# A change to a kernel

A Trainium2 kernel in raw Bass. Each change is traced through the code before it is run; then its result is given, and at the end why.

## The inputs

From the reference program:

~~~python
D_MODEL = 1024
BATCH = 1
SEQ = 256
DEPTH = 1
HEAD_DIM = 64
DIL_GROUPS = ((128, 1), (512, 4), (2048, 16))
A_HEADS_PER_GROUP = 4
A_HEADS = A_HEADS_PER_GROUP * len(DIL_GROUPS)
A_OUT = A_HEADS_PER_GROUP * HEAD_DIM
B_HEADS = 4
B_V_DIM = 2 * HEAD_DIM
B_OUT = B_HEADS * B_V_DIM
C_HEADS = 4
C_OUT = C_HEADS * HEAD_DIM
IDX_HEADS = 8
IDX_DIM = 64
TOPK_MAX = 256
D_FF = 2816
NUM_BUCKETS = 32
MAX_DISTANCE = 2048
BIAS_HEADS = A_HEADS + B_HEADS + C_HEADS
Q_BLOCK = 128
RMS_EPS = 1e-6
A_QKV_COLS = 3 * A_HEADS * HEAD_DIM
B_QK_COLS = 4 * B_HEADS * HEAD_DIM
B_V_COLS = B_HEADS * B_V_DIM
C_COLS = C_HEADS * HEAD_DIM + 2 * HEAD_DIM
IDX_COLS = IDX_HEADS * IDX_DIM + IDX_DIM + IDX_HEADS
GATE_COLS = 3 * D_MODEL
N_IN = A_QKV_COLS + B_QK_COLS + B_V_COLS + C_COLS + IDX_COLS + GATE_COLS
CTX_LEN = 256
GRID_W = 64
HY_WIDTH = 512
HY_BANDS = 16
HY_EMB = 2 * HY_BANDS + 1
HY_FILTER_ORDER = 64
HY_DECAY_TARGET = 1e-2
HY_DECAY_SHORT = 0.3
HY_DECAY_LONG = 1.5
def setup_inputs(seed=0):
    out = dict(first_inputs(seed))
    for name, value in second_inputs(seed + 1).items():
        if name != "x":
            out[name + "_2"] = value
    return out
def setup_inputs(seed=0):
    import zlib
    import numpy as np
    out = dict(_drawn_inputs(seed))
    spreads = {}
    factors = {'diff_lambda': 3.464,
     'hy_conv_b_2': 3.187,
     'hy_ffn_b1_2': 4.201,
     'hy_ffn_b2_2': 2.736,
     'hy_freq_2': 7.518,
     'rw_ln_b_2': 7.163}
    for name, (base, spread) in spreads.items():
        noise = np.random.default_rng([zlib.crc32(name.encode()), seed]).standard_normal(out[name].shape)
        drawn = base * np.exp(spread * noise) if base else spread * noise
        out[name] = jnp.asarray(drawn.astype(out[name].dtype))
    for name, factor in factors.items():
        out[name] = (out[name] * factor).astype(out[name].dtype)
    return out
~~~

## The kernel

This version passes the check below. Parts that the changes do not touch are left out, as marked.

~~~python
import math
from contextlib import ExitStack
import concourse.bass as bass
import numpy as np
from concourse import mybir
P = 128
T = 256
TT = T // P
D = 1024
KC = D // P
D_FF = 2816
FC = D_FF // P
# ... lines 13 to 15 left out
A_HEADS, B_HEADS, C_HEADS, IDX_HEADS = 12, 4, 4, 8
# ... lines 17 to 34 left out
AX_X = mybir.AxisListType.X
AX_XY = mybir.AxisListType.XY
# ... lines 37 to 42 stand in the diff
    def mark(self, name):
        self.first[name] = len(self.src)
# ... lines 45 to 56 left out
VEC_A = ["ffn1_norm", "mix_norm", "ffn2_norm", "norm1_pre_2", "norm2_pre_2", "c_2", "c_ctx_2", "mod_b_2",
         "diff_out_norm", "qk_gain"]
VEC_A_ROWS = [8, 8, 8, 8, 8, 8, 8, 48, 1, 6]
# ... lines 60 to 62 left out
ROW_A = {n: sum(VEC_A_ROWS[:i]) for i, n in enumerate(VEC_A)}
# ... lines 64 to 66 left out
class Sems:
    def __init__(self, nc, ctx, phase):
        self.nc, self.ctx, self.phase, self.made = nc, ctx, phase, {}
        ctx.callback(self.clear)
# ... lines 71 to 78 left out
class Chain:
    def __init__(self, eng, sem):
        self.eng, self.sem, self.n = eng, sem, 0
# ... lines 82 to 92 left out
def load_tiles(g, sp, upto):
    st = g.stream
    while g.issued < min(upto, len(st.src)):
        i = g.issued
        if i >= R:
            sp.wait_ge(g.tiles_split, i - R + 1)
        n, src = st.src[i]
# ... lines 100 to 102 left out
        sp.dma_start(dst, src).then_inc(g.tile_loaded[i % R], 16)
        g.issued += 1
def wait_tile(g, eng, i):
    eng.wait_ge(g.tile_loaded[i % R], 16 * (i // R + 1))
# ... lines 107 to 130 stand in the diff
    for k, i in enumerate(tiles):
        split(i)
        if k >= 2:
            after(k - 2)
    for k in range(max(0, len(tiles) - 2), len(tiles)):
        after(k)
# ... lines 137 to 140 left out
def rms_transposed(g, nc, S, src, dst, gain, shift):
# ... lines 142 to 147 left out
    def dve(eng, ch):
# ... lines 149 to 152 left out
        for t in range(TT):
            nc.vector.tensor_scalar(xn[:, t], src[:, t], ss[:, 4 + t:5 + t], None, ALU.mult).then_inc(S["normed"], 1)
        for q in range(4):
# ... lines 156 to 164 left out
            ins.then_inc(S["xt"], 1)
# ... lines 166 to 179 left out
class Normed:
    def __init__(self, nc, g, S, src, xn, j):
        self.nc, self.g, self.S, self.src, self.xn, self.j = nc, g, S, src, xn, j
# ... lines 183 to 195 left out
    def pool(self, pool):
        pool.wait_ge(self.S["n_inverse"], 1)
        for t in range(TT):
            self.nc.gpsimd.tensor_scalar(self.xn[:, t], self.src[:, t], self.g.ss[:, 6 + t:7 + t], None, ALU.mult
                                         ).then_inc(self.S["normed"], 1)
# ... lines 201 to 219 left out
    def act_hi(self, act, q):
        act.wait_ge(self.S["n_scaled"], q + 1)
        self.nc.scalar.copy(self.place(0, q), self.g.xquarter[:]).then_inc(self.S["n_hi"], 1)
    def dve_lo(self, dve, q):
        dve.wait_ge(self.S["n_hi"], q + 1)
        self.nc.vector.tensor_tensor(self.place(1, q), self.g.xquarter[:], self.place(0, q).bitcast(F32), ALU.subtract
# ... lines 226 to 233 stand in the diff
        return (self.g.ps[:, 4 + q, k * P:k * P + P], self.gain[:, kk:kk + 1],
                self.pair[0][:, kk, P * t:P * t + P], self.pair[1][:, kk, P * t:P * t + P])
# ... lines 236 to 241 left out
    def pe_half(self, pe, half):
# ... lines 243 to 270 stand in the diff
        nc.vector.reciprocal(g.ss[:, 6:8], g.ss[:, 4:6]).then_inc(S["rstd"], 1)
def setup_phase(nc, g, I):
    with ExitStack() as ctx:
        S = Sems(nc, ctx, "setup")
# ... lines 275 to 279 left out
        lamv = ctx.enter_context(nc.sbuf_tensor("lam_rows", [P, 4 * HD + 8], F32))
        n_rows = 16 * (len(VEC_A) + len(VEC_B) + 1 + 6 + 2)
        block = ctx.enter_context(nc.Block(no_gpsimd_drain=True))
# ... lines 283 to 310 left out
        def _(sp):
            sp.dma_start(g.ident[:], I["k_ident"]).then_inc(S["ident"], 16)
            put_rows(sp, VEC_B, VEC_B_ROWS, ROW_B, 1)
            sp.dma_start(g.x[:], I["x"].rearrange("b (t p) d -> p (b t) d", p=P)).then_inc(S["x"], 16)
            load_tiles(g, sp, 2)
            load_tiles(g, sp, R)
            sp.dma_start(g.causal[:], I["k_causal"]).then_inc(g.bias_stored, 16)
            sp.wait_ge(S["x"], 16)
            sp.wait_ge(S["dbias"], 1)
            sp.dma_start(g.bias_dram, dbias[:]).then_inc(g.bias_stored, 16)
        @block.tensor
        def _(pe):
            pe.wait_ge(S["ident"], 16)
            pe.wait_ge(S["rows"], n_rows)
            nc.tensor.transpose(g.ps[:, 0, 0:NA], rows[0:NA, 0, :], g.ident[0:NA, 0:NA])
            for h in range(2):
                nc.tensor.transpose(g.ps[:, 3, 12 * h:12 * h + 12], paired(wide[:])[:, 0, h], g.ident[0:12, 0:12])
            nc.tensor.transpose(g.ps[:, 1, 0:NB], rows[0:NB, 1, :], g.ident[0:NB, 0:NB]).then_inc(S["cols"], 1)
            pe.wait_ge(S["buckets"], 48)
            nc.tensor.matmul(g.ps[0:BIAS_HEADS, 2, 0:DIST], buckets[:, 0:BIAS_HEADS], buckets[:, BIAS_HEADS:],
                             start=True, stop=True).then_inc(S["bias_ps"], 1)
        @block.vector
        def _(dve):
# ... lines 334 to 343 left out
            pair = lamv[:, 0:256].rearrange("p (a b e) -> p a b e", a=2, b=2)
            ch(nc.vector.tensor_tensor(pair[:, :, 0, :], pair[:, :, 0, :], pair[:, :, 1, :], ALU.mult))
            nc.vector.tensor_reduce(lamv[:, 256:258], pair[:, :, 0, :], AX_X, ALU.add).then_inc(S["lamsum"], 1)
            dve.wait_ge(S["lamexp"], 1)
# ... lines 348 to 353 stand in the diff
        side = beside(S, ctx, name) if beside else None
        late = [ctx.enter_context(nc.sbuf_tensor(f"{name}_late_{part}", [P, LATE, T], F32R)) for part in ("hi", "lo")]
# ... lines 356 to 369 stand in the diff
        def hidden(m):
# ... lines 371 to 375 left out
        def _(sp):
            if side:
                side.start_loads(sp)
                for k in range(2 * pairs):
                    load_tiles(g, sp, first + k + R + 1)
                    side.load(sp, k)
                side.load_context(sp)
            load_tiles(g, sp, down0 + pairs + R)
            if side:
                side.store(sp)
# ... lines 386 to 448 left out
        def _(pool):
            if side:
                side.pool_start(pool)
            pool.wait_ge(S["rstd_copied"], 1)
            for m in range(pairs):
                if side and m == 5:
                    side.pool(pool)
                pool.wait_ge(S["silu"], m + 1)
                nc.gpsimd.tensor_tensor(both(silu[:, m % 2]), both(silu[:, m % 2]), per_token(rstd), ALU.mult).then_inc(S["weighed"], 1)
            if side:
                side.normed.pool(pool)
# ... lines 460 to 494 left out
class Gates:
    def __init__(self, nc, g, S, pr, parts, i0, n):
        self.nc, self.g, self.S, self.pr, self.parts, self.i0, self.n = nc, g, S, pr, parts, i0, n
# ... lines 498 to 505 left out
        ring, (hi, lo) = self.weights(q)
# ... lines 507 to 512 left out
        ring, (hi, lo) = self.weights(q)
# ... lines 514 to 516 left out
    def pe(self, pe, q):
        pe.wait_ge(*self.sem_of("gate_lo", self.g.tiles_split, q))
# ... lines 519 to 528 left out
    def copy_out(self, act, m):
# ... lines 530 to 543 left out
def mixer_phase(nc, g):
    with ExitStack() as ctx:
        S = Sems(nc, ctx, "mix")
        def sb(name, shape):
            return ctx.enter_context(nc.sbuf_tensor(name, shape, F32))
        pr = sb("proj", [P, TT, N_IN])
        ps = g.ps
        in0 = g.stream.first["w_in"]
        n_all = g.stream.first["w_branch_a"] - in0
# ... lines 553 to 560 stand in the diff
            def _(sp):
                load_tiles(g, sp, in0 + n_in + R)
            @block.tensor
            def _(pe):
                entry.pe(pe)
                for k in range(n_in):
                    if k >= 4:
                        pe.wait_ge(S1["copied"], k - 3)
                    column_product(nc, g, pe, in0 + k, ps[:, k % 4, :], entry if k == 0 else None)
            def copy_out(k):
# ... lines 571 to 574 left out
            def _(act):
                entry.act(act)
                act.wait_ge(S1["rstd"], 1)
                def copy(k):
                    wait_used(g, act, in0 + k)
                    dst, src = copy_out(k)
                    for t in range(TT):
                        ins = nc.scalar.activation(dst[:, t], src[:, t], ACT.Copy, scale=g.ss[:, 6 + t:7 + t])
                    ins.then_inc(S1["copied"], 1)
                with_splits(lambda i: split_hi(nc, g, act, i) if i >= in0 + 2 else None, tiles, copy)
            @block.vector
            def _(dve):
                entry.dve(dve)
                for i in tiles[2:]:
                    split_lo(nc, g, dve, i)
        mixer_attention(nc, g, pr, in0 + n_in, n_all - n_in)
        mixer_out(nc, g, pr)
def mixer_attention(nc, g, pr, gate0, n_gates):
    with ExitStack() as ctx:
        S = Sems(nc, ctx, "att")
# ... lines 595 to 599 left out
        parts = [ctx.enter_context(nc.sbuf_tensor(f"gate_{part}", [P, 2, WT // 4], F32R)) for part in ("whi", "wlo")]
# ... lines 601 to 610 left out
            def _(sp):
                skew = bass.AP(tensor=g.bias_dram.tensor, offset=0, ap=[[1, P], [DIST, BIAS_HEADS], [1, T]])
                sp.wait_ge(g.bias_stored, 32)
                sp.dma_start(g.bias[:], skew).then_inc(S1["skewed"], 16)
                sp.dma_start(flip[:], g.I["k_flip"]).then_inc(S1["skewed"], 16)
                load_tiles(g, sp, gate0 + 2 + R)
# ... lines 617 to 656 left out
            def _(pool):
                gates.lo(pool, 0)
                gates.lo(pool, 1)
                pool.wait_ge(S1["inverse"], 1)
                for n in (1, 3, 5):
                    nc.gpsimd.tensor_tensor(*scaled(n), ALU.mult).then_inc(S1["unit1"], 1)
                    if n == 1:
                        gates.lo(pool, 2)
                        gates.lo(pool, 3)
                for w in range(4, 10):
                    gates.lo(pool, w)
# ... lines 668 to 734 left out
def index_scores(nc, g, pr, qt, score, gates):
    with ExitStack() as ctx:
        S = Sems(nc, ctx, "idx")
# ... lines 738 to 742 left out
        block = ctx.enter_context(nc.Block(no_gpsimd_drain=True))
        pairs = [(t, m) for t in range(TT) for m in range(IDX_HEADS // 2)]
        @block.sync
        def _(sp):
            load_tiles(g, sp, gates.i0 + 3 + R)
        @block.gpsimd
        def _(pool):
            for w in range(10, 14):
                gates.lo(pool, w)
        @block.tensor
        def _(pe):
            for i, (t, m) in enumerate(pairs):
                nk = causal_keys(t)[0]
                if i >= 2:
                    pe.wait_ge(S["relu"], i - 1)
                for u in range(2):
                    lo = HD * u
                    mm = nc.tensor.matmul(ps[:, 2 * (i % 2) + u, 0:nk], qt[lo:lo + HD, QI + m, P * t:P * t + P],
                                          qt[lo:lo + HD, QI + 4, 0:nk], start=True, stop=True)
                mm.then_inc(S["raw"], 1)
                if i in (1, 2, 5, 7):
                    gates.pe(pe, {1: 8, 2: 9, 5: 10, 7: 11}[i])
        @block.scalar
        def _(act):
            gates.copy_out(act, 1)
            for i, (t, m) in enumerate(pairs):
                nk = causal_keys(t)[0]
                if i in (3, 4, 7):
                    gates.hi(act, {3: 10, 4: 11, 7: 12}[i])
                act.wait_ge(S["raw"], i + 1)
                if i >= 2:
                    act.wait_ge(S["added"], 2 * (i - 1))
                b = 2 * (i % 2)
                nc.scalar.activation(relu[:, i % 2, :, 0:nk], ps[:, b:b + 2, 0:nk], ACT.Relu, scale=HD ** -0.5).then_inc(S["relu"], 1)
            gates.hi(act, 13)
# ... lines 778 to 797 left out
    src = sc if r == 0 else wk
# ... lines 799 to 818 left out
        S = Sems(nc, ctx, "sm")
# ... lines 820 to 830 left out
        block = ctx.enter_context(nc.Block(no_gpsimd_drain=True))
# ... lines 832 to 853 left out
        def _(sp):
            load_tiles(g, sp, gates.i0 + gates.n + R)
        @block.gpsimd
        def _(pool):
            for w in range(14, 4 * gates.n):
                gates.lo(pool, w)
# ... lines 860 to 1034 left out
def column_product(nc, g, pe, i, bank, entry=None):
# ... lines 1036 to 1051 left out
def turn_rows(nc, g, pe, S, src, dst_name, n, bank0=0):
# ... lines 1053 to 1066 left out
def turned_hi(nc, g, act, S, pair, dst_name, n, bank0=0):
    for q in range(TT * n // 4):
        act.wait_ge(S[dst_name + "_turned"], q + 1)
        nc.scalar.copy(*turned_place(g, pair[0], q, n, bank0)).then_inc(S[dst_name + "_hi"], 1)
def turned_lo(nc, g, dve, S, pair, dst_name, n, bank0=0):
    for q in range(TT * n // 4):
        dve.wait_ge(S[dst_name + "_hi"], q + 1)
        lo, src = turned_place(g, pair[1], q, n, bank0)
        hi = turned_place(g, pair[0], q, n, bank0)[0]
        nc.vector.tensor_tensor(lo, src, hi.bitcast(F32), ALU.subtract).then_inc(S[dst_name], 1)
def mixer_out(nc, g, pr):
    with ExitStack() as ctx:
        S = Sems(nc, ctx, "mo")
# ... lines 1080 to 1086 stand in the diff
        br0 = g.stream.first["w_branch_a"]
        out0 = g.stream.first["w_out"]
        a, c, b0, b1 = range(br0, br0 + 4)
        block = ctx.enter_context(nc.Block(no_gpsimd_drain=True))
        def turned_o(part, q):
            x = g.xt2[part][:, :, P * (q % 2):P * (q % 2) + P]
# ... lines 1093 to 1103 left out
        def _(sp):
            load_tiles(g, sp, out0 + 4 + R)
        @block.scalar
        def _(act):
            def hi_o(q):
# ... lines 1109 to 1112 left out
                else:
                    nc.scalar.copy(dst, from_).then_inc(S["ot_hi"], 1)
# ... lines 1115 to 1118 left out
            def hi_y(q):
                act.wait_ge(S["yt_turned"], q + 1)
                nc.scalar.copy(*turned_y(0, q)).then_inc(S["yt_hi"], 1)
# ... lines 1122 to 1136 left out
            split_hi(nc, g, act, out0)
            hi_y(0)
            hi_y(1)
            split_hi(nc, g, act, out0 + 1)
            hi_y(2)
# ... lines 1142 to 1147 stand in the diff
                pool.wait_ge(S["gated"], 3 + t)
                nc.gpsimd.tensor_tensor(y[:, t], y[:, t], tmp[:, t], ALU.add).then_inc(S["y_ac"], 1)
        @block.vector
        def _(dve):
            ch = Chain(dve, S["dve"])
            v = nc.vector
            def lo_o(q):
# ... lines 1155 to 1157 left out
                if q >= 2:
                    v.scalar_tensor_tensor(dst, from_, dnorm, hi, ALU.mult, ALU.subtract).then_inc(S["ot"], 1)
                else:
                    v.tensor_tensor(dst, from_, hi, ALU.subtract).then_inc(S["ot"], 1)
# ... lines 1162 to 1168 left out
            def lo_y(q):
                dve.wait_ge(S["yt_hi"], q + 1)
                dst, from_ = turned_y(1, q)
                v.tensor_tensor(dst, from_, turned_y(0, q)[0].bitcast(F32), ALU.subtract).then_inc(S["yt"], 1)
# ... lines 1173 to 1205 left out
            split_lo(nc, g, dve, out0 + 2)
            split_lo(nc, g, dve, out0 + 3)
            for t in range(TT):
                if t:
                    wait_used(g, dve, out0 + 3)
                else:
# ... lines 1212 to 1217 stand in the diff
                for n, k in enumerate(chunks):
# ... lines 1219 to 1258 left out
            part(out0 + 3, 0, 6, 4, False, True).then_inc(S["first_summed"], 1)
            part(out0 + 2, 1, 4, 4, False, False).then_inc(g.split_used, 1)
            part(out0 + 3, 1, 6, 4, False, True).then_inc(g.split_used, 1)
def token_product(nc, g, pe, lhs, i0, n_tiles, k0=0):
# ... lines 1263 to 1278 left out
def allocate(nc, ctx, g):
# ... lines 1280 to 1283 left out
    g.ring = sb("ring", [P, R, WT])
    g.ident, g.va, g.vb = sb("ident", [P, P]), sb("va", [P, NA]), sb("vb", [P, NB])
    g.ones, g.pairs = sb("ones", [P, T]), sb("pairs", [P, 2, 12])
    g.lam, g.ss = sb("lam", [P, 1]), sb("ss", [P, 8])
    g.x, g.xquarter = sb("x", [P, TT, D]), sb("xquarter", [P, 4, P])
    with ExitStack() as same:
        g.ex_first = same.enter_context(nc.sbuf_tensor("ex_first", [P, 2, WT], F32))
    g.xt2 = [ctx.enter_context(nc.sbuf_tensor(f"xt_{part}", [P, KC, T], F32R)) for part in ("hi", "lo")]
    g.tile_loaded = [ctx.enter_context(nc.semaphore(f"tile_loaded_{i}")) for i in range(R)]
# ... lines 1293 to 1298 stand in the diff
        st.mark(name)
        for c in range(0, D_FF, 256):
            for w in (gate, up):
                st.add(WT, w[:, c:c + 256].rearrange("(k p) n -> p k n", p=P))
# ... lines 1303 to 1309 left out
def first_block(nc, g, I, ctx, dump=None):
# ... lines 1311 to 1369 left out
class Modulation:
    steps = {k: 2 if k in (5, 8, 11, 14, 17) else 1 for k in range(2, 21)}
    TAPS, NORM, LAST, SPEC = 6, 12, 13, 14
    def __init__(self, nc, g, I, S, ctx, name):
        def sb(nm, shape, scope=ctx):
            return scope.enter_context(nc.sbuf_tensor(f"{name}_{nm}", shape, F32))
        self.nc, self.g, self.I, self.S, self.ps = nc, g, I, S, g.ps
# ... lines 1377 to 1387 left out
        self.normed = Normed(nc, g, S, self.cx, g.xn, 1)
# ... lines 1389 to 1398 left out
        I, S = self.I, self.S
        self.load_tile(sp, 0)
        for dst, src in ((self.feat[:], I["k_feat"]), (self.w1[:], I["hy_ffn_w1_2"][0]), (self.w2[:], I["hy_ffn_w2_2"][0]),
                         (self.w3[:], I["hy_ffn_w3_2"][0])):
# ... lines 1403 to 1405 left out
        for dst, src in ((self.fz[:], I["k_fz"].rearrange("(t p) n -> p t n", p=P)),
                         (self.decay[:], I["k_decay"].rearrange("(t p) n -> p t n", p=P))):
# ... lines 1408 to 1412 left out
        src = self.I["mod_w_2"][0][:, 256 * i:256 * i + 256].rearrange("(k p) n -> p k n", p=P)
# ... lines 1414 to 1420 left out
        S = self.S
# ... lines 1422 to 1437 left out
        S = self.S
# ... lines 1439 to 1441 left out
    def pe(self, pe, k):
        S, ps, mm_, fz = self.S, self.ps, self.nc.tensor.matmul, self.fz
# ... lines 1444 to 1481 left out
        if self.SPEC <= k < self.SPEC + 4:
            j = k - self.SPEC
            pe.wait_ge(S["spectrum"], j + 1)
            for t in range(TT):
                side = self.fsum if j < 2 else self.fdiff
# ... lines 1487 to 1545 left out
        S, nc, g = self.S, self.nc, self.g
# ... lines 1547 to 1550 left out
        S, nc = self.S, self.nc
# ... lines 1552 to 1565 left out
    def side(self, j):
# ... lines 1567 to 1571 left out
        S, tt = self.S, self.nc.gpsimd.tensor_tensor
# ... lines 1573 to 1581 left out
        S, g, ps, v, arg, k2 = self.S, self.g, self.ps, self.nc.vector, self.arg, self.k2
# ... lines 1583 to 1616 left out
        S, g, v = self.S, self.g, self.nc.vector
# ... lines 1618 to 1637 left out
def feature_product(g, nc, pe, S, i0, n_chunks, x, banks=4, after={}):
# ... lines 1639 to 1658 left out
def mix_neighbours(v, ch, dst, src, own, prev, nxt, add=None):
# ... lines 1660 to 1669 left out
class UnitKeys:
    def __init__(self, nc, g, I, S, sb, keys, banks, squares=None):
        self.nc, self.g, self.I, self.S, self.keys, self.banks = nc, g, I, S, keys, banks
        self.squares, self.norm = squares or sb("key_squares", [P, PAIRS, T]), sb("key_norm", [RW_HEADS, 2, T])
        self.sum, self.back = sb("head_sum", [P, PAIRS * RW_HEADS]), sb("head_back", [RW_HEADS, RW_WIDTH])
# ... lines 1675 to 1713 left out
def context_phase(nc, g, I, z):
    with ExitStack() as ctx:
        S = Sems(nc, ctx, "ctx")
        def sb(name, shape):
            return ctx.enter_context(nc.sbuf_tensor(name, shape, F32))
# ... lines 1719 to 1725 stand in the diff
        @block.sync
        def _(sp):
            units.load(sp)
            load_tiles(g, sp, i0 + 5)
            load_lora(g, sp, I, 0)
            load_tiles(g, sp, i0 + 5 + R)
        @block.tensor
        def _(pe):
            feature_product(g, nc, pe, S, i0, 9, g.xt2, after={7: units.pe_sums, 8: units.pe_back})
        @block.gpsimd
        def _(pool):
            normed.pool(pool)
            pool.wait_ge(S["keys_mixed"], PAIRS)
            units.pool(pool)
        @block.scalar
        def _(act):
# ... lines 1742 to 1744 left out
            def copy_out(k):
                for n in range(2 * k, min(2 * k + 2, 9)):
                    wait_feature(g, act, S, i0, n, 8)
                    nc.scalar.copy(raw[:, n, :], g.ps[:, n % 4, 0:T]).then_inc(S["fcopied"], 1)
                if k == 0:
                    normed.act_squares(act)
                if k == 1:
                    normed.act_root(act)
                if k == 2:
                    act.wait_ge(S["keys_mixed"], PAIRS)
# ... lines 1755 to 1761 stand in the diff
            act.wait_ge(S["consts"], 96)
        @block.vector
        def _(dve):
            ch = Chain(dve, S["dve"])
            def mix(k):
# ... lines 1767 to 1775 left out
                if k == 0:
                    normed.dve_mean(dve)
                if k == 1:
                    normed.dve_inverse(dve)
                if k == 3:
                    units.dve_sums(dve)
# ... lines 1782 to 1788 stand in the diff
        S = Sems(nc, ctx, "proj2")
        def sb(name, shape):
            return ctx.enter_context(nc.sbuf_tensor("pj_" + name, shape, F32))
        raw = sb("raw", [P, 4, T])
# ... lines 1793 to 1799 stand in the diff
        tiles = range(i0, i0 + nf // 2)
        features = IN2_ORDER
        block = ctx.enter_context(nc.Block(no_gpsimd_drain=True))
        @block.sync
        def _(sp):
            for dst, src in ((fz[:], I["k_fz"].rearrange("(t p) n -> p t n", p=P)), (gi[:], I["k_gi"].rearrange("(k p) n -> p k n", p=P)),
                             (alt[:], I["k_alt"])):
                sp.dma_start(dst, src).then_inc(S["consts"], 16)
            units.load(sp)
            load_lora(g, sp, I, 0)
            load_tiles(g, sp, i0 + nf // 2 + R)
        @block.tensor
        def _(pe):
# ... lines 1813 to 1844 left out
            feature_product(g, nc, pe, S, i0, nf, g.xt2, banks,
                            after={11: turn, 13: spectrum, 18: key_sums, 21: lambda pe: back(pe, 0), 24: last})
        @block.gpsimd
        def _(pool):
            pool.wait_ge(S["mixed"], 8)
            nc.gpsimd.tensor_tensor(zh[:, 4:8], zh[:, 4:8], zh[:, 8:12], ALU.mult).then_inc(S["z"], 1)
            pool.wait_ge(S["mixed"], 16)
            units.pool(pool)
        @block.scalar
        def _(act):
            def copy_out(k):
                for n in (2 * k, 2 * k + 1):
                    wait_feature(g, act, S, i0, n, nf - 1)
                    if n >= 4:
                        act.wait_ge(S["mixed"], n - 3)
                    nc.scalar.copy(raw[:, n % 4, :], ps[:, n % banks, 0:T]).then_inc(S["fcopied"], 1)
                if k == 5:
                    act.wait_ge(S["zturn"], 1)
                    for t in range(TT):
                        nc.scalar.copy(zt[:, t], ps[:, 4 + t, :]).then_inc(S["zt"], 1)
# ... lines 1865 to 1868 left out
                if k == 10:
# ... lines 1870 to 1876 stand in the diff
            v = nc.vector
            def mix(n):
# ... lines 1879 to 1905 left out
            def after(k):
# ... lines 1907 to 1920 left out
                    units.dve_inverse(dve)
# ... lines 1922 to 1928 stand in the diff
            return ctx.enter_context(nc.sbuf_tensor(f"{name}_{n}", shape, F32))
# ... lines 1930 to 1933 left out
        if not ctx_only:
# ... lines 1935 to 1942 left out
        S = Sems(nc, ctx, name + "i")
# ... lines 1944 to 1951 left out
        before = States(nc, g, S, store, part, st, ctx_only, 0) if d else None
# ... lines 1953 to 1955 left out
        block = ctx.enter_context(nc.Block(no_gpsimd_drain=True))
# ... lines 1957 to 1960 left out
        first, last = (CH - 1, 0) if d else (0, CH - 1)
# ... lines 1962 to 1964 left out
            def _(sp):
                sp.wait_ge(S["lora"], 1)
                load_lora(g, sp, I, 1)
# ... lines 1968 to 2079 left out
def recurrence_chunks(nc, g, ar, bk, tok, pc, store, part, ctx_only, name, d):
    with ExitStack() as ctx:
        def sb(nm, shape):
            return ctx.enter_context(nc.sbuf_tensor(f"{name}c_{nm}", shape, F32))
        S = Sems(nc, ctx, name + "c")
# ... lines 2085 to 2101 left out
        block = ctx.enter_context(nc.Block(no_gpsimd_drain=True))
# ... lines 2103 to 2247 left out
        def _(pool):
            tt, copy = nc.gpsimd.tensor_tensor, nc.gpsimd.tensor_copy
# ... lines 2250 to 2350 left out
class States:
    def __init__(self, nc, g, S, store, part, st, ctx_only, d):
        self.nc, self.g, self.S, self.store, self.part, self.st, self.ctx_only, self.d = nc, g, S, store, part, st, ctx_only, d
        self.moves = NCH if ctx_only else NCH - 1
# ... lines 2355 to 2357 left out
        nc, S, st, ps, part = self.nc, self.S, self.st, self.g.ps, self.part
# ... lines 2359 to 2405 left out
def recurrence_states(nc, g, store, part, st, ctx_only, name, d):
    with ExitStack() as ctx:
# ... lines 2408 to 2413 stand in the diff
            for n in range(NCH):
# ... lines 2415 to 2425 stand in the diff
            for n in range(states.moves):
                states.dve_step(dve, n)
                if normed and 1 <= n < 5:
                    normed.dve_lo(dve, n - 1)
                if normed and n < 4:
                    normed.dve_scale(dve, n)
            if not ctx_only:
                states.dve_outputs(dve)
def merge_phase(nc, g, I, z, yh, store):
    with ExitStack() as ctx:
        S = Sems(nc, ctx, "mg")
# ... lines 2437 to 2440 left out
        hsel = sb("hsel", [P, 2])
# ... lines 2442 to 2448 stand in the diff
        ps, v = g.ps, nc.vector
        i0, hy0, rw0, out0 = (g.stream.first[n] for n in ("w_gates", "hy_proj", "rw_proj", "w_out_2"))
        block = ctx.enter_context(nc.Block(no_gpsimd_drain=True))
# ... lines 2452 to 2456 left out
        def _(sp):
            for dst, src in ((lng[:], I["rw_ln_g_2"].to_broadcast([P, RW_WIDTH])), (lnb[:], I["rw_ln_b_2"].to_broadcast([P, RW_WIDTH])),
                             (gup[:], I["rw_g_up_2"][0]), (hsel[:], I["k_headsel"]), (post[:], g.post_dram[0:1, 0].to_broadcast([P, D]))):
                sp.dma_start(dst, src).then_inc(S["consts"], 16)
            load_tiles(g, sp, out0 + 4)
            freed = {s: max(i for i in range(out0, out0 + R) if i % R in (s, s + 1)) for s in (0, 2)}
            for s in sorted(freed, key=freed.get):
                sp.wait_ge(g.tiles_split, freed[s] + 1)
                load_expert_pair(nc, g, sp, I, 0, s + 2, s + 2)
# ... lines 2466 to 2476 left out
        def _(pe):
# ... lines 2478 to 2520 left out
            tile_product(nc, g, pe, g.xt2, out0, 1, 0, True, False).then_inc(g.split_used, 1)
            tile_product(nc, g, pe, g.xt2, out0 + 1, 1, 2, False, False).then_inc(g.split_used, 1)
            pe.wait_ge(S["mt"], 4)
            tile_product(nc, g, pe, g.xt2, out0 + 2, 0, 4, False, False)
            tile_product(nc, g, pe, g.xt2, out0 + 3, 0, 6, False, True).then_inc(S["first_tile"], 1)
            tile_product(nc, g, pe, g.xt2, out0 + 2, 1, 4, False, False).then_inc(g.split_used, 1)
            tile_product(nc, g, pe, g.xt2, out0 + 3, 1, 6, False, True).then_inc(g.split_used, 1)
        @block.scalar
        def _(act):
            def gate(i):
                wait_used(g, act, i0 + i)
# ... lines 2532 to 2538 stand in the diff
                    act.wait_ge(S["var"], 1)
# ... lines 2540 to 2542 left out
            nc.scalar.copy(g.xt2[0][:, 0:4], yh[:]).then_inc(S["yh_hi"], 1)
# ... lines 2544 to 2546 left out
            for t in range(TT):
                nc.scalar.copy(*branch_rows(0, t)).then_inc(S["yt_hi"], 1)
            split_hi(nc, g, act, out0 + 1)
            def hi(q):
                act.wait_ge(S["mt_turned"], q + 1)
                nc.scalar.copy(*turned_mixed(0, q)).then_inc(S["mt_hi"], 1)
# ... lines 2553 to 2556 left out
            for t in range(TT):
                wait_sum(act, t, out0 + 3, 2)
# ... lines 2559 to 2563 left out
                act.wait_ge(S["next_mean"], t + 1)
                nc.scalar.activation(g.ss[:, 4 + t:5 + t], g.ss[:, 2 + t:3 + t], ACT.Sqrt).then_inc(S["next_root"], 1)
# ... lines 2566 to 2572 stand in the diff
            v.memset(ss[:, 6:8], 0.0).then_inc(S["q"], 1)
            ch(v.tensor_reduce(st[:, :, 0], heads(y), AX_X, ALU.add))
            ch(v.tensor_scalar(st[:, :, 0], st[:, :, 0], 1.0 / HD, None, ALU.mult))
            for t in range(TT):
                m3 = st[:, t, 0].unsqueeze(2).to_broadcast([P, RW_HEADS, HD])
                ch(v.tensor_tensor(cen[:, t].rearrange("p (h e) -> p h e", e=HD), y[:, t].rearrange("p (h e) -> p h e", e=HD), m3, ALU.subtract))
# ... lines 2579 to 2594 left out
            v.tensor_tensor(g.xt2[1][:, 0:4], yh[:], g.xt2[0][:, 0:4].bitcast(F32), ALU.subtract).then_inc(S["yh"], 1)
# ... lines 2596 to 2612 left out
            def mix(t):
# ... lines 2614 to 2642 left out
def expert_slot(g, n, first=False):
# ... lines 2644 to 2651 left out
        src = I[("exp_w1_2", "exp_w3_2")[j // KC]][0].rearrange("e (k p h) f -> p (e k) (h f)", h=2, p=P)
    else:
        src = I["exp_w2_2"][0].rearrange("e (k p h) n -> p (e k) (h n)", h=4, p=P)
# ... lines 2655 to 2660 left out
def router_phase(nc, g, I, xet, mt, aff):
    with ExitStack() as ctx:
        S = Sems(nc, ctx, "rt")
# ... lines 2664 to 2668 left out
        with ExitStack() as early:
            xt = early.enter_context(nc.sbuf_tensor("rt_xt", [P, KC, T], F32))
# ... lines 2671 to 2673 left out
        gain, shift = g.scale[:, 2, :], g.shift[:, 2, :]
        block = ctx.enter_context(nc.Block(no_gpsimd_drain=True))
        @block.sync
        def _(sp):
            sp.dma_start(rw[:].rearrange("p (j h) e -> p j (h e)", h=2), I["router_w_2"][0].rearrange("(j p h) e -> p j (h e)", p=P, h=2)
                         ).then_inc(S["consts"], 16)
            sp.dma_start(iota[:], I["k_iota"]).then_inc(S["consts"], 16)
            load_expert_pair(nc, g, sp, I, 0, 0, None)
            for j in range(R + 2, ER + 2, 2):
                load_expert_pair(nc, g, sp, I, 0, j, j)
# ... lines 2684 to 2717 left out
        def _(act):
            act.wait_ge(S["turned"], 1)
            for k in range(4, 8):
                ins = nc.scalar.activation(xt[:, k], ps[:, k // 2, T * (k % 2):T * (k % 2) + T], ACT.Identity,
                                           scale=gain[:, k:k + 1], bias=shift[:, k:k + 1])
                if k > 5:
                    ins.then_inc(S["xt_late"], 1)
            act.wait_ge(S["max"], 1)
            for t in range(TT):
                nc.scalar.activation(aff[:, t], ps[:, 4, NE * t:NE * t + NE], ACT.Exp, bias=st[:, t, 1:2],
                                     accum_out=st[:, t, 2:3]).then_inc(S["exp"], 1)
            for t in range(TT):
                nc.scalar.copy(xn_hi[:, t], g.xn[:, t]).then_inc(S["xn_hi"], 1)
        @block.gpsimd
        def _(pool):
            pool.wait_ge(S["logits"], 1)
            for t in range(TT):
                pool.wait_ge(S["xn_hi"], t + 1)
                nc.gpsimd.tensor_tensor(xn_lo[:, t], g.xn[:, t], xn_hi[:, t].bitcast(F32), ALU.subtract).then_inc(S["xn_lo"], 1)
# ... lines 2737 to 2740 left out
                v.tensor_scalar(g.xn[:, t], g.x[:, t], g.ss[:, 6 + t:7 + t], None, ALU.mult).then_inc(S["normed"], 1)
# ... lines 2742 to 2770 left out
        S = Sems(nc, ctx, "ex")
# ... lines 2772 to 2780 left out
        block = ctx.enter_context(nc.Block(no_gpsimd_drain=True))
# ... lines 2782 to 2901 left out
def second_block(nc, g, I, out_dram, dump=None):
    with ExitStack() as ctx:
# ... lines 2904 to 2908 left out
        with ExitStack() as rec:
# ... lines 2910 to 2915 left out
            with ExitStack() as c1:
                g.xn = c1.enter_context(nc.sbuf_tensor("xn", [P, TT, D], F32))
# ... lines 2918 to 2928 left out
            with ExitStack() as c1:
                g.xn = c1.enter_context(nc.sbuf_tensor("xn_lat", [P, TT, D], F32))
# ... lines 2931 to 2942 left out
        with ExitStack() as c1:
            g.xn = c1.enter_context(nc.sbuf_tensor("xn_moe", [P, TT, D], F32))
# ... lines 2945 to 2994 left out
    g.I = I
    g.stream = Stream()
# ... lines 2997 to 3009 left out
    arrays, I = {}, {}
# ... lines 3011 to 3013 left out
        I[name] = nc.dram_tensor(f"in_{name}", a.shape, mybir.dt.from_np(a.dtype), kind="ExternalInput").ap()
    for name, a in (constants() | constants_2()).items():
        arrays[name] = a
        I[name] = nc.dram_tensor(name, a.shape, mybir.dt.from_np(a.dtype), kind="ExternalInput").ap()
# ... lines 3018 to 3021 left out
~~~

## The check

Each version is built for the chip and then run in the instruction-level simulator with its race detector on. The run must end, and the outputs must be finite and agree with the reference within bounds. A version can fail by a data race, a semaphore race, a deadlock, NaN or inf, wrong values, a read of memory that it has not written, or a refusal by the build. The simulator fills memory that was never written with NaN and refuses most reads of bytes that still belong to an earlier tile. The race detector takes semaphore waits and drains, with what follows from them, as order. Queue order serves between TensorE's matmuls and transposes, except in the row-tile case below; on another engine it does not order a compute instruction's write after an earlier compute instruction's read, whatever the distance. It also counts as data races, when nothing orders them, two engines on one PSUM bank and 32-partition quadrant, reads included; two matmuls from different row tiles of one tiling mode into one bank and quadrant; and two Pool instructions in which different Q7 cores both read or both write the same 16 partitions, the cores being counted from each operand's start partition. A wait on an engine's compute instruction covers its earlier compute instructions. Most reads of SBUF or PSUM bytes last written under another tensor's name are refused, padding included.

## Change 1, to the kernel above

~~~diff
--- before.py
+++ after.py
@@ -37,6 +37,7 @@
 WT = 2048
 R = 4
 H = 3
+SPLIT_FROM = 101600 // 4
 class Stream:
     def __init__(self):
         self.src, self.first = [], {}
@@ -107,24 +108,33 @@
 def tile3(g, i, k):
     n = g.stream.src[i][0]
     return g.ring[:, i % R, 0:n].rearrange("p (k n) -> p k n", k=k)
-def split_buffers(nc, ctx, g, name):
-    g.whi = ctx.enter_context(nc.sbuf_tensor(f"{name}_whi", [P, H, WT], F32R))
-    g.wlo = ctx.enter_context(nc.sbuf_tensor(f"{name}_wlo", [P, H, WT], F32R))
+def split_buffers(nc, ctx, g):
+    with ExitStack() as same:
+        same.enter_context(nc.sbuf_tensor("below_splits", [P, SPLIT_FROM], F32))
+        g.whi = same.enter_context(nc.sbuf_tensor("whi", [P, H, WT], F32R))
+        g.wlo = same.enter_context(nc.sbuf_tensor("wlo", [P, H, WT], F32R))
+def split_slot(i):
+    return (i + 2) % H
 def split_hi(nc, g, act, i):
     s, n = i, g.stream.src[i][0]
     wait_tile(g, act, i)
     if s >= H:
         act.wait_ge(g.split_used, s - H + 1)
-    nc.scalar.copy(g.whi[:, s % H, 0:n], g.ring[:, i % R, 0:n]).then_inc(g.hi_done, 1)
+    nc.scalar.copy(g.whi[:, split_slot(i), 0:n], g.ring[:, i % R, 0:n]).then_inc(g.hi_done, 1)
 def split_lo(nc, g, dve, i):
     s, n = i, g.stream.src[i][0]
     dve.wait_ge(g.hi_done, s + 1)
-    nc.vector.tensor_tensor(g.wlo[:, s % H, 0:n], g.ring[:, i % R, 0:n], g.whi[:, s % H, 0:n].bitcast(F32),
+    nc.vector.tensor_tensor(g.wlo[:, split_slot(i), 0:n], g.ring[:, i % R, 0:n], g.whi[:, split_slot(i), 0:n].bitcast(F32),
+                            ALU.subtract).then_inc(g.tiles_split, 1)
+def pool_split_lo(nc, g, pool, i):
+    s, n = i, g.stream.src[i][0]
+    pool.wait_ge(g.hi_done, s + 1)
+    nc.gpsimd.tensor_tensor(g.wlo[:, split_slot(i), 0:n], g.ring[:, i % R, 0:n], g.whi[:, split_slot(i), 0:n].bitcast(F32),
                             ALU.subtract).then_inc(g.tiles_split, 1)
 def split_pair(g, pe, i, k):
     s, n = i, g.stream.src[i][0]
     pe.wait_ge(g.tiles_split, s + 1)
-    return [w[:, s % H, 0:n].rearrange("p (k n) -> p k n", k=k) for w in (g.whi, g.wlo)]
+    return [w[:, split_slot(i), 0:n].rearrange("p (k n) -> p k n", k=k) for w in (g.whi, g.wlo)]
 def wait_used(g, eng, i):
     eng.wait_ge(g.split_used, i + 1)
 def with_splits(split, tiles, after):
@@ -226,8 +236,9 @@
                                      ).then_inc(self.S["n_xt"], 1)
 class Entry:
     order = [(0, 0), (1, 0), (0, 1), (1, 1)]
-    def __init__(self, nc, g, S, src, gain, pair, first):
+    def __init__(self, nc, g, S, src, gain, pair, first, ready=0):
         self.nc, self.g, self.S, self.src, self.gain, self.pair, self.first = nc, g, S, src, gain, pair, first
+        self.ready = ready
     def quarter(self, q, k):
         t, half = self.order[q]
         kk = 4 * half + k
@@ -243,28 +254,32 @@
         pe.wait_ge(self.S["xt"], 2 * half + 2)
     def act(self, act):
         nc, g, S = self.nc, self.g, self.S
-        split_hi(nc, g, act, self.first)
+        if self.ready < 1:
+            split_hi(nc, g, act, self.first)
         for q in range(4):
             act.wait_ge(S["turned"], q + 1)
             for k in range(4):
                 ps, gain, hi, lo = self.quarter(q, k)
                 ins = nc.scalar.activation(hi, ps, ACT.Copy, scale=gain)
             ins.then_inc(S["xt_hi"], 1)
-        split_hi(nc, g, act, self.first + 1)
+        if self.ready < 2:
+            split_hi(nc, g, act, self.first + 1)
         for t in range(TT):
             nc.scalar.activation(g.xn[:, t], self.src[:, t], ACT.Square, accum_out=g.ss[:, t:t + 1]).then_inc(S["squares"], 1)
         act.wait_ge(S["mean"], 1)
         nc.scalar.activation(g.ss[:, 4:6], g.ss[:, 2:4], ACT.Sqrt).then_inc(S["root"], 1)
     def dve(self, dve):
         nc, g, S = self.nc, self.g, self.S
-        split_lo(nc, g, dve, self.first)
+        if self.ready < 1:
+            split_lo(nc, g, dve, self.first)
         for q in range(4):
             dve.wait_ge(S["xt_hi"], q + 1)
             for k in range(4):
                 ps, gain, hi, lo = self.quarter(q, k)
                 ins = nc.vector.scalar_tensor_tensor(lo, ps, gain, hi.bitcast(F32), ALU.mult, ALU.subtract)
             ins.then_inc(S["xt"], 1)
-        split_lo(nc, g, dve, self.first + 1)
+        if self.ready < 2:
+            split_lo(nc, g, dve, self.first + 1)
         dve.wait_ge(S["squares"], TT)
         nc.vector.tensor_scalar(g.ss[:, 2:4], g.ss[:, 0:2], 1.0 / D, EPS, ALU.mult, ALU.add).then_inc(S["mean"], 1)
         dve.wait_ge(S["root"], 1)
@@ -348,6 +363,7 @@
             ch(nc.vector.tensor_tensor(lamv[:, 260:261], lamv[:, 258:259], lamv[:, 259:260], ALU.subtract))
             ch(nc.vector.tensor_scalar(g.lam[:], lamv[:, 260:261], LAM_INIT, None, ALU.add))
 LATE = 8
+NEXT = 2
 def ffn_phase(nc, g, name, gain_row, beside=None):
     with ExitStack() as ctx:
         S = Sems(nc, ctx, name)
@@ -356,14 +372,13 @@
         early = [ctx.enter_context(nc.sbuf_tensor(f"{name}_hid_{part}", [P, FC - LATE, T], F32R)) for part in ("hi", "lo")]
         silu = ctx.enter_context(nc.sbuf_tensor(f"{name}_silu", [P, 2, 2 * T], F32))
         tmp = ctx.enter_context(nc.sbuf_tensor(f"{name}_tmp", [P, 2 * T], F32))
-        split_buffers(nc, ctx, g, name)
         xt, ps = g.xt2, g.ps
         first = g.stream.first[name]
         down0 = g.stream.first[name + "_down"]
-        entry = Entry(nc, g, S, g.x, g.va[:, gain_row:gain_row + KC], xt, first)
+        entry = Entry(nc, g, S, g.x, g.va[:, gain_row:gain_row + KC], xt, first, 1 if side else 0)
         diag, rstd = g.xquarter[:, 0:2], g.xquarter[:, 2:4].rearrange("p a n -> p (a n)")
         pairs = FC // 2
-        tiles = list(range(first, down0 + pairs))
+        tiles = list(range(first, down0 + pairs + NEXT))
         block = ctx.enter_context(nc.Block(no_gpsimd_drain=True))
         def both(x):
             return x.rearrange("p (f t) -> p f t", f=2)
@@ -553,8 +568,7 @@
         n_in = -(-GATE_COL // 256)
         with ExitStack() as inner:
             S1 = Sems(nc, inner, "mixin")
-            split_buffers(nc, inner, g, "mixin")
-            entry = Entry(nc, g, S1, g.x, g.va[:, ROW_A["mix_norm"]:ROW_A["mix_norm"] + KC], g.xt2, in0)
+            entry = Entry(nc, g, S1, g.x, g.va[:, ROW_A["mix_norm"]:ROW_A["mix_norm"] + KC], g.xt2, in0, NEXT)
             tiles = list(range(in0, in0 + n_in))
             block = inner.enter_context(nc.Block(no_gpsimd_drain=True))
             @block.sync
@@ -1080,7 +1094,6 @@
         def sb(name, shape):
             return ctx.enter_context(nc.sbuf_tensor(name, shape, F32))
         ps, o = g.ps, g.o
-        split_buffers(nc, ctx, g, "mixout")
         y, tmp, sq = pr[:, :, 0:D], pr[:, :, D:2 * D], pr[:, :, 2 * D:2 * D + 512]
         st = sb("st", [P, TT, 8])
         dnorm = col(g, "diff_out_norm")
@@ -1142,6 +1155,7 @@
             hi_y(3)
             split_hi(nc, g, act, out0 + 2)
             split_hi(nc, g, act, out0 + 3)
+            split_hi(nc, g, act, out0 + 4)
         @block.gpsimd
         def _(pool):
             for t in range(TT):
@@ -1212,6 +1226,8 @@
                     dve.wait_ge(S["first_summed"], 4)
                 xs = g.x[:, t]
                 v.tensor_tensor(xs, summed(4, t), xs, ALU.add)
+                if t == 0:
+                    split_lo(nc, g, dve, out0 + 4)
         @block.tensor
         def _(pe):
             def turn(src, t, chunks, bank, turned):
@@ -1293,6 +1309,7 @@
     g.hi_done, g.tiles_split, g.split_used = (
         ctx.enter_context(nc.semaphore(n)) for n in ("hi_done", "tiles_split", "split_used"))
     g.issued = 0
+    split_buffers(nc, ctx, g)
 def first_stream(st, I):
     def ffn(name):
         gate, up = I[f"{name}_w_gate"][0], I[f"{name}_w_up"][0]
@@ -1719,7 +1736,6 @@
         raw, table = sb("ctx_raw", [P, 9, T]), sb("ctx_table", [P, 1])
         normed = Normed(nc, g, S, g.x, g.xn, 0)
         units = UnitKeys(nc, g, I, S, sb, z[:, 4:8], (5, 6))
-        split_buffers(nc, ctx, g, "ctx")
         i0 = g.stream.first["w_state"]
         tiles = range(i0, i0 + 5)
         block = ctx.enter_context(nc.Block(no_gpsimd_drain=True))
@@ -1755,7 +1771,7 @@
                     units.act_squares(act)
                 if k == 3:
                     units.act_root(act)
-            with_splits(lambda i: split_hi(nc, g, act, i), tiles, copy_out)
+            with_splits(lambda i: split_hi(nc, g, act, i) if i >= i0 + NEXT else None, tiles, copy_out)
             nc.scalar.activation(table[:], g.ones[:, 0:1], ACT.Tanh)
             act.wait_ge(S["lora_mixed"], 1)
             nc.scalar.activation(z[0:64, 12, :], z[0:64, 12, :], ACT.Tanh)
@@ -1782,7 +1798,7 @@
                     units.dve_inverse(dve)
                 if k == 4:
                     units.dve_units(dve)
-            with_splits(lambda i: split_lo(nc, g, dve, i), tiles, mix)
+            with_splits(lambda i: split_lo(nc, g, dve, i) if i >= i0 + NEXT else None, tiles, mix)
             dve.wait_ge(S["normed"], TT)
 def project_phase(nc, g, I, z, zh, yh):
     with ExitStack() as ctx:
@@ -1793,7 +1809,6 @@
         fz, gi, alt = sb("fz", [P, TT, 2 * T + 1]), sb("gi", [P, 4, T]), sb("alt", [1, T])
         zt, ys, ny, cross = sb("zt", [P, TT, HY_W]), sb("ys", [P, 4, HY_W]), sb("ny", [1, HY_W]), sb("cross", [P, 4, T])
         units = UnitKeys(nc, g, I, S, sb, z[:, 4:8], (3, 6), zt[:].rearrange("p t n -> p (t n)").rearrange("p (c n) -> p c n", c=PAIRS))
-        split_buffers(nc, ctx, g, "proj")
         ps, hs = g.ps, g.hs
         i0 = g.stream.first["w_in_2"]
         nf, banks = HYC + RWC, 3
@@ -1870,7 +1885,7 @@
                     units.act_root(act)
                     act.wait_ge(S["mixed"], features.index(HYC + 12) + 1)
                     nc.scalar.activation(z[0:64, 12, :], z[0:64, 12, :], ACT.Tanh)
-            with_splits(lambda i: split_hi(nc, g, act, i), tiles, copy_out)
+            with_splits(lambda i: split_hi(nc, g, act, i) if i > i0 else None, tiles, copy_out)
         @block.vector
         def _(dve):
             ch = Chain(dve, S["dve"])
@@ -1922,7 +1937,7 @@
                 if k == 11:
                     dve.wait_ge(S["ny"], 1)
                     gate(0)
-            with_splits(lambda i: split_lo(nc, g, dve, i), tiles, after)
+            with_splits(lambda i: split_lo(nc, g, dve, i) if i > i0 else None, tiles, after)
 def recurrence_phase(nc, g, I, z, store, ctx_only, name):
     with ExitStack() as ctx:
         def sb(n, shape):
@@ -2408,6 +2423,7 @@
         S = Sems(nc, ctx, name + "s")
         states = States(nc, g, S, store, part, st, ctx_only, d)
         normed = Normed(nc, g, S, g.x, g.xn, 0) if ctx_only else None
+        following = g.stream.first["w_in_2" if ctx_only else "w_gates"]
         block = ctx.enter_context(nc.Block(no_gpsimd_drain=True))
         @block.tensor
         def _(pe):
@@ -2415,11 +2431,15 @@
                 states.pe_step(pe, n)
                 if normed and n < 4:
                     normed.pe(pe, n)
-        if normed:
-            @block.scalar
-            def _(act):
+        @block.scalar
+        def _(act):
+            split_hi(nc, g, act, following)
+            if normed:
                 for q in range(4):
                     normed.act_hi(act, q)
+        @block.gpsimd
+        def _(pool):
+            pool_split_lo(nc, g, pool, following)
         @block.vector
         def _(dve):
             states.dve_start()
@@ -2442,7 +2462,6 @@
         slg, q = sb("slg", [P, T]), sb("q", [P, PAIRS, T])
         cen, st = sb("cen", [P, TT, RW_WIDTH]), sb("st", [P, TT, 4, RW_HEADS])
         sq = z[:, 4:8, :].rearrange("p c n -> p (c n)").rearrange("p (t f) -> p t f", t=TT)
-        split_buffers(nc, ctx, g, "merge")
         mixed, tmp = sb("mixed", [P, TT, D]), sb("tmp", [P, TT, D])
         ss = sb("ss", [P, 8])
         y, vt = store["y"], store["v"]
@@ -2532,7 +2551,8 @@
                 nc.scalar.activation(gates[:, :, 256 * i:256 * i + 256],
                                      ps[:, i % 2, :].rearrange("p (t n) -> p t n", t=TT), ACT.Sigmoid).then_inc(S["gates"], 1)
             for k in range(10):
-                split_hi(nc, g, act, i0 + k)
+                if k:
+                    split_hi(nc, g, act, i0 + k)
                 if k == 1:
                     nc.scalar.activation(slg[:], z[:, 13, :], ACT.Sigmoid).then_inc(S["slg"], 1)
                 if k == 4:
@@ -2566,7 +2586,7 @@
         @block.vector
         def _(dve):
             ch = Chain(dve, S["dve"])
-            for i in range(3):
+            for i in range(1, 3):
                 split_lo(nc, g, dve, i0 + i)
             for c in range(PAIRS):
                 ch(v.scalar_tensor_tensor(q[:, c], z[:, c], col(g, "rw_r_k_2", c), store["kmod"][:, c], ALU.mult, ALU.mult))
~~~

### Trace

1. Hunks in order.
- `SPLIT_FROM = 101600 // 4`: a 101600-byte spacer per partition.
- `split_buffers`: `whi`, `wlo` are made once above `below_splits` and released with `same`; slot becomes `(i + 2) % H`. `pool_split_lo` is new and increments `tiles_split` from Pool.
- `Entry`: `ready` skips up to two splits.
- `ffn_phase`: no own buffers; `tiles` grows by `NEXT` = 2; `ready` is 1 with `side`, else 0.
- `mixer_phase`: ready = 2, no own buffers.
- `mixer_out`: Act and DVE also split `out0 + 4`.
- `allocate`: makes the split buffers last.
- context: the first two tiles are skipped. project: the first is skipped.
- `recurrence_states`: Act splits hi of `following`, Pool splits lo.
- merge: tile `i0` is skipped on Act and DVE.

2. Space. Per partition `whi` and `wlo` take 3 x 2048 x 4 = 24576 bytes each, 49152 together, so spacer plus splits take 150752. The usable space of about 208 KiB leaves about 62,000 for what `allocate` made before. The printed part is ring 32768, xt2 16384, x 8192, xquarter 2048, ones 1024, ident 512, va 456 (114 columns), pairs 96, ss 32, lam 4: 61516, plus `vb`, whose width is left out, and lines 1280 to 1283. The exact total cannot be formed. The buffers lie near the top of the space. A phase that formerly held 49152 bytes of splits beside its other tensors would have kept those tensors below about this point. No overlap is shown by the printed lines.

3. Slots. With H = 3 a shift by 2 is still a rotation: tiles i and i + 3 share a slot, and `act.wait_ge(g.split_used, s - H + 1)` waits for tile i - 3. hi, lo and `split_pair` all use `split_slot(i)`. This closes.

4. Do the tile numbers join? FFN 1 has 22 + 11 tiles, 0 to 32; `w_in` starts at 33 if the marks follow the phases. `load_tiles(g, sp, down0 + pairs + R)` goes to tile 36, so 33 and 34 are loaded in the FFN. Tile 34 waits for `split_used` >= 32, met by tile 31's use. The FFN callbacks receiving the two extra indices are in left-out lines; no verdict rests on them. In mixin `ready` = 2 and `tiles[2:]` skip the same two tiles on Act and DVE. Counts agree.

5. `mixer_out`. Say out0 = 68. hi of 72 waits `split_used` >= 70, which PE reaches after tile 69. It does not depend on DVE's residual add. DVE runs `split_lo` 70, 71, waits for `first_summed`, adds t = 0, splits 72, then waits for tile 71's use. `load_tiles(g, sp, out0 + 4 + R)` loads 72. PE's needs are already queued ahead, so there is no cycle. FFN 2 then must have `ready` = 1; which FFN has `beside` is left out.

6. Context: FFN 2's two extra tiles are `w_state` i0 and i0 + 1, and both lambdas use `i >= i0 + NEXT`. All increments of `tiles_split` up to here come from DVE, apart from the gates' on Pool, whose last ones PE consumes through `gates.pe`. Closed.

7. `recurrence_states`, numbers with w_state = 105 to 109 and `w_in_2` = 110 as an illustration. Act: tile 110 loaded by context's `load_tiles(g, sp, i0 + 5 + R)`, `split_used` >= 108 met. Pool: `pool.wait_ge(g.hi_done, s + 1)` is 111, then subtracts into `wlo` slot (110 + 2) % 3 = 1 and increments `tiles_split` to 111. GpSimd touches only SBUF (`ring`, `whi`, `wlo`), so the operands are legal; `gates.lo` is of the same kind. Each Q7 core works on its own 16 partitions.

8. Who waits for that Pool instruction in its own block? PE runs `pe_step` and `normed.pe`, Act ends with `normed.act_hi`, DVE with `normed.dve_lo` and `dve_outputs`. None waits for `tiles_split`. The printed Blocks around Pool work are `nc.Block(no_gpsimd_drain=True)`, this one included, so the block's end does not drain Pool. The Trainium skill's PSUM page warns that a sequencer-only operation increments once earlier work is dispatched, not completed; a barrier without a drain on Pool therefore does not show that the subtraction is done. Context's last DVE line, `dve.wait_ge(S["normed"], TT)`, is just such a wait on Pool's work before a block ends.

9. Does the next phase order it? In project, DVE skips i0 and its first split is 111: `dve.wait_ge(g.hi_done, 112)`. That comes from Act's hi of 111, which waits for `tile_loaded` and `split_used` >= 109. Tile 111's load waited for `tiles_split` >= 108. None of these contains Pool's increment. DVE then increments `tiles_split`. PE's first `split_pair` for tile 110 waits for 111. Pool's increment alone meets it, but so does DVE's increment for tile 111 if Pool is still working. The count from 110 to 111 has two unordered sources.

10. Consequences: PE may read `wlo` slot 1 before Pool has written it, and SP's load of tile 114 over ring slot 110 % 4 = 2, which waits for `tiles_split` >= 111, may pass while Pool still reads that slot. Pool's own next waits (`S["mixed"]`) come later and do not hold DVE. The simulator may never realise that order, yet a semaphore race is about the order that waits prove.

11. The same in merge with `w_gates` = 123: DVE's `for i in range(1, 3)` starts with 124, waits for `hi_done` >= 125 and increments `tiles_split`, while Pool's lo of 123 was waited on by nobody. PE's wait for 124 can be met by either.

12. Could another line save it? `Sems.clear` and the rest of the block's exit (lines 71 to 78 and the builder) are not printed; if they wait for Pool's completion, the order would hold. The explicit flag and the closing wait in context speak against it.

13. Weighing. Slots, tile counts and reuse waits close where they can be seen. The fault met first is the `tiles_split` increment that moves from Pool to DVE across a block end with no Pool drain: PE's first wait in project can be met by different increments. The data races on `wlo` and the ring follow from it. A semaphore race is forecast; the remaining chance of a pass rests on the block's exit covering Pool.

Verdict before the run: it fails with a semaphore race (chance of passing: 36 in 100).

### Result

The version failed with a semaphore race.

~~~text
SemaphoreRace: DVE (I-12064) increments semaphore 106:tiles_split from 111 to 112 and is not ordered after PE (I-11208)'s wait for it >= 111, which can be met by Pool (I-11094) (incremented it to 111) and also by this update: on hardware the wait may pass after either.
~~~

## Trying a fix

Steps 8 to 11 found this fault: Pool's increment to 111 is tile 110's, DVE's from 111 to 112 is tile 111's. A repair must order DVE after Pool; one wait ending `recurrence_states` covers project and the same slip in merge.

~~~diff
--- before.py
+++ after.py
@@ -2452,4 +2452,5 @@
             if not ctx_only:
                 states.dve_outputs(dve)
+            dve.wait_ge(g.tiles_split, following + 1)
 def merge_phase(nc, g, I, z, yh, store):
     with ExitStack() as ctx:
~~~

DVE passes the new wait only after Pool's subtraction, so its next increment follows the one that PE's wait counts. With `following` = 110 the wait is for 111, exactly Pool's count. Pool needs only Act's hi split of a tile loaded earlier, so no cycle appears. No space is added. The remaining risk is a fault first reached in project or merge, such as a left-out tensor over the split buffers; a pass is likelier. Chance of passing: 82 in 100.

The patched version passed the check.

The run confirms that the one wait removes the race and that the check finds no other fault; the patched version was not run on a chip. The patch cures the fault and keeps the early split. It gives up any overlap of Pool's subtraction with the block's exit and the next phase's start. Waits at the start of DVE's work in project and merge could serve instead. The text before the run says that a repair must order DVE after Pool; that is too strict, since DVE could also make both increments itself, as it did before the change. That merge raced before was not shown by a run of its own.

## Why change 1 failed

The deciding rule is that of the check's message: a wait for a count must not be open to two increments with no order between them. An increment that the wait did not count is safe when it is ordered after the wait, or after the increments that the wait counted. Before the change DVE split every tile of this phase, so one queue made the increments.

A chip can be harmed: a semaphore only counts, so PE could read `wlo` before Pool has written it. Whether timing ever does so is not run.

The trace in hindsight. Steps 8 and 9 decided it, and both hold. The illustrative 110 in step 7 turned out to be the real tile number. Recounted: 61516 bytes, slot 1, ring slot 2, and the waits 108, 109, 111 and 112 all hold.

Step 12's doubt is settled: the unprinted block exit gives the checker no order after Pool. Steps 4, 5 and 6 rested on left-out lines for the FFN callbacks, which FFN has `beside`, and the gates' semaphore; step 2's remark on overlap was a guess. The one message of the failing run shows neither step 11's race in merge nor the follow-on hazards of step 10.

To carry over. When one increment of a counting semaphore moves to another engine, check that the next increment is ordered after the moved one, or else after every wait that counts the moved one but not the next; a block end without a Pool drain did not supply that order here.
